# A change to a kernel

A Trainium2 kernel in raw Bass. Each change is traced through the code before it is run; then its result is given, and at the end why.

## The inputs

From the reference program:

~~~python
D_MODEL = 1024
BATCH = 1
SEQ = 512
DEPTH = 1
D_CONV = D_MODEL
CONV_A_WIDTH = 31
D_RNN = 1536
N_RNN_HEADS = 16
RNN_HEAD_DIM = D_RNN // N_RNN_HEADS
CONV_B_WIDTH = 4
LRU_C = 8.0
D_FF = 4 * D_MODEL
EPS = 1e-6
SPLITS = (D_CONV, D_CONV, D_RNN, D_RNN, D_MODEL, D_MODEL)
D_IN = sum(SPLITS)
DEPTH_2 = 2
N_A_LAYERS = DEPTH_2 // 2
N_B_LAYERS = DEPTH_2 - N_A_LAYERS
HGRN_EXPAND = 128
HGRN_HEADS = D_MODEL // HGRN_EXPAND
HGRN_DK = HGRN_EXPAND
HGRN_DV = D_MODEL // HGRN_HEADS
HGRN_CHUNK = 64
MLA_HEADS = 16
MLA_NOPE = 128
MLA_ROPE = 64
MLA_V = 128
MLA_Q_LORA = 256
MLA_KV_LORA = 256
ROPE_THETA = 10000.0
QBLOCK = 128
D_FF_2 = 4 * D_MODEL
_drawn_inputs = setup_inputs
def setup_inputs(seed=0):
    out = dict(first_inputs(seed))
    for name, value in second_inputs(seed + 1).items():
        if name != "x":
            out[name + "_2"] = value
    return out
def setup_inputs(seed=0):
    import zlib
    import numpy as np
    out = dict(_drawn_inputs(seed))
    spreads = {}
    factors = {'g_mix': 4.281,
     'conv_a_b': 2.858,
     'ln_g': 5.279,
     'ln_b': 6.024,
     'b_rg_a': 8.0,
     'b_rg_x': 8.0,
     'g_mlp': 2.754,
     'hgrn_norm_2': 3.411,
     'hgrn_g_norm_2': 4.615,
     'mla_norm_2': 8.0,
     'mla_q_norm_2': 8.0,
     'kv_in_norm_2': 8.0,
     'kv_norm_2': 8.0,
     'final_norm_2': 8.806,
     'mlp_norm_2': 3.877}
    for name, (base, spread) in spreads.items():
        noise = np.random.default_rng([zlib.crc32(name.encode()), seed]).standard_normal(out[name].shape)
        drawn = base * np.exp(spread * noise) if base else spread * noise
        out[name] = __import__('jax').numpy.asarray(drawn.astype(out[name].dtype))
    for name, factor in factors.items():
        out[name] = (out[name] * factor).astype(out[name].dtype)
    return out
~~~

## The kernel

This version passes the check below. Parts that the changes do not touch are left out, as marked.

~~~python
from contextlib import ExitStack
import numpy as np
import concourse.bass as bass
from concourse import mybir
P = 128
T = 512
TB = T // P
D = 1024
KD = D // P
D_RNN = 1536
RT = D_RNN // P
TAPS_A = 31
# ... lines 13 to 19 left out
SCALE = float(NOPE + ROPE) ** -0.5
# ... lines 21 to 53 left out
def build_program(nc, a, out):
    ctx = ExitStack()
    with ctx:
        top = [nc.sbuf_base + (-nc.sbuf_base) % 32]
        def place(name, shape, dt, at=None):
# ... lines 59 to 63 left out
        def sem(name):
            return ctx.enter_context(nc.semaphore(name))
        raw, _ = place("raw", [P, 2, 2048], F32)
        w_hi, _ = place("w_hi", [P, 2, 2048], F32R)
        w_lo, _ = place("w_lo", [P, 2, 2048], F32R)
        vec, _ = place("vec", [P, N_COLUMNS], F32)
        ident, _ = place("ident", [P, P], F32)
        ones, _ = place("ones", [P, P], F32)
        small, _ = place("small", [P, 128], F32)
        tmp, a_tmp = place("tmp", [P, 4, T], F32)
        rst, a_rst = place("rst", [P, 2, T], F32)
        X, _ = place("X", [P, KD, T], F32)
        XH, a_xh = place("XH", [P, KD, T], F32R)
        XL, _ = place("XL", [P, KD, T], F32R)
        S = top[0]
        TILE = T * 4
        x_tm, _ = place("x_tm", [P, TB, D], F32, S)
        CO, _ = place("CO", [P, KD, T], F32, S)
        LR, _ = place("LR", [P, 6, T], F32, S)
        MH, _ = place("MH", [P, KD, T], F32R, S)
        V, _ = place("V", [P, RT, T], F32, S + 8 * TILE)
        VGH, _ = place("VGH", [P, RT, T], F32R, S + 8 * TILE)
        G, _ = place("G", [P, RT, T], F32, S + 20 * TILE)
        VGL, _ = place("VGL", [P, RT, T], F32R, S + 20 * TILE)
        XBR, _ = place("XBR", [P, RT, 4 + T], F32, S + 20 * TILE)
        SBG, _ = place("SBG", [P, KD, T], F32, S + 32 * TILE)
        ML, _ = place("ML", [P, KD, T], F32R, S + 32 * TILE)
        GA, _ = place("GA", [P, KD, T], F32, S + 40 * TILE)
        M, _ = place("M", [P, KD, T], F32, S + 40 * TILE)
        PAD = TAPS_A - 1
        UP, _ = place("UP", [P, 2, PAD + T], F32, a_tmp + 2 * TILE)
        VH, _ = place("VH", [P, 3, T], F32R, a_tmp)
        VL, _ = place("VL", [P, 3, T], F32R, a_tmp + 3 * TILE)
        assert a_rst == a_tmp + 4 * TILE
        at_end = S + 48 * TILE
        FH, _ = place("FH", [P, KD, T], F32R, S)
        FL, _ = place("FL", [P, KD, T], F32R, S + KD * TILE)
        base = S
        OH, _ = place("OH", [P, KD, T], F32R, base)
        OL, _ = place("OL", [P, KD, T], F32R, base + 8 * TILE)
# ... lines 104 to 118 left out
        AH, _ = place("AH", [P, HEADS_M, T], F32R, a_xh)
        AL, _ = place("AL", [P, HEADS_M, T], F32R, S)
        base = S + 16 * TILE
        KN, _ = place("KN", [P, 4, T], F32, base)
        QN, _ = place("QN", [P, 4, T], F32, base + 4 * TILE)
        VT, _ = place("VT", [P, TB, 512], F32, base + 8 * TILE)
        TRIANGLE = TB * (TB + 1) // 2 * P
        PM, _ = place("PM", [P, 2, TRIANGLE], F32, base + 12 * TILE)
        PT, _ = place("PT", [P, TRIANGLE], F32, base + 17 * TILE)
        QR, _ = place("QR", [P, 4, T], F32, base + 20 * TILE)
        KR, _ = place("KR", [P, T], F32, base + 24 * TILE)
# ... lines 130 to 133 left out
        CKH, _ = place("CKH", [P, 2, T], F32R, base + 28 * TILE)
        CKL, _ = place("CKL", [P, 2, T], F32R, base + 30 * TILE)
        CQH, _ = place("CQH", [P, 2, T], F32R, a_tmp)
        CQL, _ = place("CQL", [P, 2, T], F32R, a_tmp + 2 * TILE)
        CK, _ = place("CK", [P, 4, T], F32, S + 8 * TILE)
        XH2, _ = place("XH2", [P, KD, T], F32R, base)
        XL2, _ = place("XL2", [P, KD, T], F32R, base + 8 * TILE)
# ... lines 141 to 143 left out
        ps = ctx.enter_context(nc.psum_tensor("ps", [P, 8, T], F32))
        raw_in = [sem("raw_in_0"), sem("raw_in_1")]
        hi_done = sem("hi_done")
        lo_done = sem("lo_done")
        halves = sem("halves")
        band_in = sem("band_in")
        band_zero = sem("band_zero")
        parts_in = sem("parts_in")
        consts_in = sem("consts_in")
        x_in = sem("x_in")
        out_done = sem("out_done")
        S_ = {}
        def s_(name):
            if name not in S_:
                S_[name] = sem(name)
            return S_[name]
        taken_over = {
            "a_exp": ("lru_b", RT), "a_mask": ("lru_e", RT), "a_max": ("lru_iv", RT), "a_nmax": ("lru_m", RT),
            "a_pm": ("lru_m1", RT), "a_pt": ("lru_r", RT), "a_ptc": ("lru_s", RT), "a_pv": ("lru_t", RT),
            "a_qk": ("lru_x", RT), "a_rs": ("vg_hi", RT), "ah_done": ("vg_t", RT), "al_done": ("vh_done", RT),
            "kn_done": ("vl_done", RT), "qn_done": ("gb_zz", RT), "qr_a": ("gb_p", RT),
# ... lines 165 to 189 left out
        def sig(n, what):
            return s_(kind_of[n] + "_" + what)
        def at(n, what, value):
            stages = kinds[kind_of[n]]
            return sig(n, what), value + sum(signals(m, what) for m in stages[:stages.index(n)])
        def half_at(c, j=1):
            return 2 * c + (5 + j)
        def col(name, k=0, n=1):
            return vec[:, COLUMN[name] + k:COLUMN[name] + k + n]
        def dcol(name, k):
            return vec[:, bass.ds(k + COLUMN[name], 1)]
# ... lines 201 to 203 left out
        def w1(t, s, kt):
            v = t[:, s, 0:kt * P].rearrange("p (k n) -> p k n", k=kt)
            return [v[:, k] for k in range(kt)]
        def rows(b):
            return slice(b * (b + 1) // 2 * P, (b + 1) * (b + 2) // 2 * P)
        class Count:
            def __init__(self, eng, name):
                self.eng, self.sem, self.at = eng, s_(name), 0
            def put(self, instruction):
                instruction.then_inc(self.sem, 1)
                self.at = self.at + 1
                return self.at
            def wait(self, value=None):
                self.eng.wait_ge(self.sem, self.at if value is None else value)
        def inverse_act(act, n, width, dst=None):
            act.activation(rst[:, 0], ps[:, 7], ACT.Ln, bias=col("eps"), scale=1.0 / width).then_inc(sig(n, "ln"), 1)
# ... lines 220 to 234 stand in the diff
                    act.activation(XH[:, k], tmp[:, 2 + k % 2], ACT.Copy).then_inc(sig(n, "hi"), 1)
# ... lines 236 to 242 stand in the diff
                dve.wait_ge(*at(n, "inv", 1))
            for k in range(KD + 1):
                if k < KD:
                    if split and k >= 2:
                        dve.wait_ge(*at(n, "lo", k - 1))
                    dve.scalar_tensor_tensor(tmp[:, 2 + k % 2] if split else X[:, k], X[:, k],
                                             col(gain, off + k), rst[:, 1], ALU.mult, ALU.mult)\
                        .then_inc(sig(n, "t"), 1)
                if split and k >= 1:
                    dve.wait_ge(*at(n, "hi", k))
                    dve.tensor_tensor(XL[:, k - 1], tmp[:, 2 + (k - 1) % 2], XH[:, k - 1].bitcast(F32),
                                      ALU.subtract).then_inc(sig(n, "lo"), 1)
        def scaled_act(act, n, ready, gain, off=0, xh=XH):
            for k in range(KD):
                act.wait_ge(*ready(k))
                act.activation(xh[:, k], X[:, k], ACT.Copy, scale=col(gain, off + k)).then_inc(sig(n, "hi"), 1)
# ... lines 259 to 265 left out
        def scaled_dve(dve, n, gain, off=0, xh=XH, xl=XL):
            for k in range(KD):
                dve.wait_ge(*at(n, "hi", k + 1))
                dve.scalar_tensor_tensor(xl[:, k], X[:, k], col(gain, off + k), xh[:, k].bitcast(F32), ALU.mult,
                                         ALU.subtract).then_inc(sig(n, "lo"), 1)
        def squares_dve(dve, n):
            for k in range(1, KD):
                dve.wait_ge(*at(n, "sq", k + 1))
                if k >= 2:
                    dve.wait_ge(*at(n, "add", k - 1))
                dve.tensor_tensor(rst[:, 0], rst[:, 0] if k >= 2 else tmp[:, 0], tmp[:, k % 4], ALU.add)\
                    .then_inc(sig(n, "add"), 1)
            dve.wait_ge(*at(n, "inv", 1))
        def squares_pe(pe, n):
            pe.wait_ge(*at(n, "add", KD - 1))
            pe.matmul(ps[:, 7], ones[:], rst[:, 0], start=True, stop=True).then_inc(sig(n, "mean"), 1)
# ... lines 282 to 290 stand in the diff
            def load8(c, s, w, col0, row0=0, waited=False):
                if not waited:
                    slot_free(c)
                v = raw[:, s].rearrange("p (k n) -> p k n", k=8)
                for h in range(2):
                    sp.dma_start(v[:, 4 * h:4 * h + 4],
                                 w[bass.ds(row0 + 512 * h, 512), bass.ds(col0, 256)]
# ... lines 298 to 415 left out
        def _(pool):
            pool.sem_inc(lo_done, 2)
# ... lines 418 to 428 left out
                    split_lo(2 * i + s, s)
        @block.scalar
        def _(act):
            def split_hi(c, s):
# ... lines 433 to 449 stand in the diff
                    for j in range(4):
                        act.wait_ge(halves, half_at(2 * i + c + j // 2, j % 2))
                        act.activation(dst[:, bass.ds(4 * i + j, 1), off:off + T], ps[:, j:j + 1], func,
                                       bias=dcol("b_in", 4 * i + bias + j)).then_inc(ev, 1)
                        if j % 2:
                            split_hi(2 * i + c + j // 2 + 2, j // 2)
            columns("xb", 3, XBR, ACT.Identity, 2 * KD, 4)
            c = FIRST["ug"]
            with act.Fori(0, 4) as i:
                for j in range(4):
                    act.wait_ge(halves, half_at(2 * i + c + j // 2, j % 2))
                    act.activation((CO, GA)[j // 2][:, bass.ds(2 * i + j % 2, 1)], ps[:, j:j + 1],
                                   (ACT.Identity, ACT.Sigmoid)[j // 2],
                                   bias=dcol("b_in", 2 * i + KD * (j // 2) + j % 2)).then_inc(ev, 1)
# ... lines 464 to 470 left out
            for k in range(KD):
# ... lines 472 to 474 left out
                act.activation(tmp[:, k % 4], CO[:, k], ACT.Square).then_inc(s_("xc_sq"), 1)
            def gelu_act(g):
                for j in range(3):
                    if g:
                        act.wait_ge(s_("gb_g"), 3 * g - 2 + j)
                    act.wait_ge(ev, 4 + 28 + 3 * g + j + 1)
                    act.activation(ps[:, 4 + j], G[:, 3 * g + j], ACT.Square).then_inc(s_("gb_zz"), 1)
                for j in range(3):
                    act.wait_ge(s_("gb_p"), 3 * g + j + 1)
                    act.activation(ps[:, 4 + j], ps[:, 4 + j], ACT.Tanh, scale=0.7978845608028654)\
                        .then_inc(s_("gb_th"), 1)
            c = FIRST["sa"]
            act.wait_ge(s_("u_done"), KD)
            for i in range(2):
                for j in range(4):
                    act.wait_ge(halves, half_at(2 * i + c + j // 2, j % 2))
                    act.activation(M[:, 4 * i + j], ps[:, j], ACT.Sigmoid, bias=col("b_in", 40 + 4 * i + j))\
# ... lines 492 to 541 stand in the diff
                    act.wait_ge(s_("m_done"), 4 * i + j + 5)
                    act.activation(MH[:, bass.ds(4 * i + j, 1)], M[:, bass.ds(4 * i + j, 1)], ACT.Copy)\
                        .then_inc(s_("mh_done"), 1)
                    split_hi(4 * i + c + j + 2, j % 2)
# ... lines 546 to 670 left out
            with act.Fori(0, 4) as i:
# ... lines 672 to 685 left out
                def exps(h):
                    for b in range(TB):
                        act.wait_ge(*att("a_nmax", 16 * i + 4 * h + b + 1))
                        act.wait_ge(*att("a_pt", 16 * i + 4 * h + b + 1))
                        act.activation(PM[:, h % 2, rows(b)], ps[:, b, 0:(b + 1) * P], ACT.Exp,
                                       bias=small[:, 100 + b:101 + b], scale=SCALE,
# ... lines 692 to 697 left out
                def out_hi(h):
                    act.wait_ge(*att("a_pv", 4 * i + h + 2))
                    act.activation(AH[:, bass.ds(4 * i + h, 1)], ps[:, 6:7], ACT.Copy).then_inc(att("ah_done", 0)[0], 1)
# ... lines 701 to 710 left out
            norm_act(act, "n_fin1", lambda k: at("mlp2", "dn", 28 + k + 1), split=False)
            for g in range(TB * 2):
                act.wait_ge(s_("y_turned"), g + 1)
                act.activation(y_tm[:, g // 2, (g % 2) * 512:(g % 2) * 512 + 512], ps[:, g % 4], ACT.Copy)\
                    .then_inc(s_("y_out"), 1)
        @block.vector
        def _(dve):
            dve.memset(XBR[:, :, 0:4], 0.0).then_inc(s_("pads"), 1)
            dve.wait_ge(consts_in, 48)
            lam = Count(dve, "lam_abs")
            chain = Count(dve, "chain")
            nl, ab, e, sm = small[:, 0:12], small[:, 12:24], small[:, 24:36], small[:, 36:48]
            zz, rr, ch = small[:, 48:60], small[:, 72:84], small[:, 60:72]
            lam.put(dve.tensor_scalar(nl, col("lam", 0, 12), -1.0, None, ALU.mult))
            lam.wait()
            lam.put(dve.tensor_tensor(ab, nl, col("lam", 0, 12), ALU.max))
            norm_dve(dve, "n_mix", "g_mix")
# ... lines 728 to 749 left out
            ev = s_("z_evac")
# ... lines 751 to 769 left out
            with dve.Fori(0, 4) as i:
# ... lines 771 to 775 left out
                for tap in range(TAPS_A):
                    for n in range(2):
# ... lines 778 to 785 left out
                        else:
                            dve.wait_ge(cs, base + 2 * (tap - 2) + n + 1)
                            dve.scalar_tensor_tensor(acc, src, w, acc, ALU.mult, ALU.add).then_inc(cs, 1)
                for n in range(2):
                    t = bass.ds(2 * i + n, 1)
                    dve.wait_ge(cs, base + 2 * (TAPS_A - 1) + n + 1)
                    dve.tensor_tensor(CO[:, t], CO[:, t], tmp[:, n:n + 1], ALU.add).then_inc(cs, 1)
                dve.wait_ge(cs, base + 2 * TAPS_A + 2)
            dve.wait_ge(s_("mu_done"), 1)
            for k in range(KD):
                dve.tensor_tensor(CO[:, k], CO[:, k], rst[:, 1], ALU.subtract).then_inc(s_("xc_done"), 1)
            for k in range(1, KD):
                dve.wait_ge(s_("xc_sq"), k + 1)
                if k >= 2:
                    dve.wait_ge(s_("xc_add"), k - 1)
# ... lines 801 to 806 stand in the diff
                    dve.tensor_scalar(w, w, 0.044715, 1.0, ALU.mult, ALU.add).then_inc(s_("gb_q"), 1)
                for j in range(3):
                    w = ps[:, 4 + j]
                    dve.wait_ge(s_("gb_q"), 3 * g + j + 1)
                    dve.tensor_tensor(w, w, G[:, 3 * g + j], ALU.mult).then_inc(s_("gb_p"), 1)
                for j in range(3):
# ... lines 813 to 874 stand in the diff
            c = FIRST["bo"]
            with dve.Fori(0, 2) as i:
                for j in range(4):
                    t = bass.ds(4 * i + j, 1)
                    dve.wait_ge(halves, half_at(4 * i + c + j))
# ... lines 880 to 882 left out
                    dve.tensor_tensor(M[:, t], M[:, t], SBG[:, t], ALU.add).then_inc(s_("m_done"), 1)
                    dve.wait_ge(s_("mh_done"), 4 * i + j + 1)
                    dve.tensor_tensor(ML[:, t], M[:, t], MH[:, t].bitcast(F32), ALU.subtract).then_inc(s_("ml_done"), 1)
            def residual(n, c, per, banks_free):
                xs = sig(n, "x")
                dve.wait_ge(*banks_free)
                dve.sem_inc(xs, 4)
# ... lines 890 to 906 left out
                            dve.tensor_tensor(t2, t, t, ALU.mult).then_inc(sig(n, "sq"), 1)
# ... lines 908 to 932 left out
            for k in range(KD):
                dve.wait_ge(*at("n_hg", "hi", k + 1))
                dve.scalar_tensor_tensor(XL[:, k], X[:, k], small[:, 48 + k:49 + k], XH[:, k].bitcast(F32), ALU.mult,
                                         ALU.subtract).then_inc(sig("n_hg", "lo"), 1)
            for k in range(1, KD):
                for n, acc in enumerate((HZ, HF)):
                    dve.wait_ge(s_("f_sq"), 2 * k + n + 1)
                    if k >= 2:
                        dve.wait_ge(s_("f_add"), 2 * (k - 2) + n + 1)
                    dve.tensor_tensor(acc[:], acc[:] if k >= 2 else tmp[:, 2 * n], tmp[:, 2 * n + k % 2], ALU.add)\
                        .then_inc(s_("f_add"), 1)
            dve.wait_ge(consts_in, 48 + 32)
            mk = HE[:, 0:2].rearrange("p l t -> p (l t)")
            dve.tensor_copy(masks[:, 0:7 * 256].rearrange("p (l c t) -> p l c t", l=7, c=TB),
                            mk[:, 0:7 * 64].rearrange("p (l c t) -> p l c t", l=7, c=1).to_broadcast([P, 7, TB, 64]))\
                .then_inc(s_("h_ready"), 1)
            dve.tensor_copy(masks[:, 7 * 256:9 * 256].rearrange("p (c t) -> p c t", c=TB),
                            mk[:, 7 * 64:MASK_COLUMNS].rearrange("p (c t) -> p c t", c=1).to_broadcast([P, TB, P]))\
                .then_inc(s_("h_ready"), 1)
            dve.wait_ge(s_("lb_done"), 1)
            dve.tensor_scalar(small[:, 112:120], small[:, 88:96], -1.0, 1.0, ALU.mult, ALU.add).then_inc(s_("h_ready"), 1)
# ... lines 954 to 958 left out
            dve.tensor_tensor(rst[:, 1], rst[:, 1], rst[:, 0], ALU.mult).then_inc(s_("f_sums"), 1)
# ... lines 960 to 982 left out
            def decays_dve(h, n):
# ... lines 984 to 998 left out
                last = b4[:, :, P - 1:P].to_broadcast([P, TB, P])
                dve.tensor_tensor(HKD[:, n].rearrange("p (c t) -> p c t", t=P), last, b4, ALU.subtract)\
                    .then_inc(s_("h_kd_arg"), 1)
                for l, m in enumerate(LEVELS):
                    bv = b.rearrange("p (g u t) -> p g u t", u=2, t=m)
                    ev = HE[:, l].rearrange("p (g u t) -> p g u t", u=2, t=m)
# ... lines 1005 to 1011 left out
            def decayed_dve(h, n):
# ... lines 1013 to 1017 left out
                for l, m in enumerate(LEVELS):
                    ev = HE[:, l].rearrange("p (g u t) -> p g u t", u=2, t=m)
# ... lines 1020 to 1058 left out
            for k in range(KD):
                dve.scalar_tensor_tensor(X[:, k], X[:, k], col("g_final", k), rst[:, 0], ALU.mult, ALU.mult)\
                    .then_inc(chain.sem, 1)
# ... lines 1062 to 1064 left out
            head_dve(6, 0)
            head_dve(7, 1, more=False)
            residual("hwo", FIRST["hwo"], 2, (s_("ho_done"), HEADS_H))
            scaled("n_mlp1", "mlp_norm_2")
            mlp_dve("mlp1")
# ... lines 1070 to 1079 stand in the diff
                    dve.scalar_tensor_tensor(CK[:, 2 + k], CK[:, k], col(gain, k), inv, ALU.mult, ALU.mult)\
                        .then_inc(sig(n, "t"), 1)
                for k in range(2):
# ... lines 1083 to 1089 stand in the diff
            dve.wait_ge(consts_in, 48 + 32 + 64)
            dve.wait_ge(s_("kr_raw"), 1)
            dve.wait_ge(*at("ckv", "lo", 2))
            kc = chain
            dve.wait_ge(s_("kr_swap"), 1)
            kc.put(dve.tensor_tensor(tmp[:, 2], ps[:, 3], sin_t[:], ALU.mult))
            kc.put(dve.tensor_tensor(KR[:], QR[:, 2], cos_t[:], ALU.mult))
# ... lines 1097 to 1103 stand in the diff
            dve.sem_inc(att("al_done", 0)[0], 1)
            with dve.Fori(0, 4) as i:
                for h in range(2):
                    dve.wait_ge(*att("qr_raw", 2 * i + h + 1))
                    dve.wait_ge(*att("qr_swap", 2 * i + h + 1))
                    dve.tensor_tensor(rst[:, 0], ps[:, 6 + h], sin_t[:], ALU.mult).then_inc(att("qr_a", 0)[0], 1)
                    dve.tensor_tensor(QR[:, h], QR[:, 2 + h], cos_t[:], ALU.mult).then_inc(att("qr_a", 0)[0], 1)
                    dve.wait_ge(*att("qr_a", 4 * i + 2 * h + 2))
                    dve.tensor_tensor(QR[:, h], QR[:, h], rst[:, 0], ALU.add).then_inc(att("qr_done", 0)[0], 1)
                    dve.wait_ge(*att("qr_done", 2 * i + h + 1))
                def row_max(h):
                    for b in range(TB):
# ... lines 1116 to 1118 left out
                        dve.tensor_tensor(dg, dg, neg_t[:], ALU.add).then_inc(att("a_mask", 0)[0], 1)
# ... lines 1120 to 1135 left out
                for h in range(4):
# ... lines 1137 to 1140 left out
                    dve.tensor_tensor(AL[:, bass.ds(4 * i + h, 1)], ps[:, 6:7], AH[:, bass.ds(4 * i + h, 1)].bitcast(F32),
                                      ALU.subtract).then_inc(att("al_done", 0)[0], 1)
            residual("mwo", FIRST["mwo"], 1, att("al_done", 1 + HEADS_M))
            scaled("n_mlp2", "mlp_norm_2", 8, XH2, XL2)
            mlp_dve("mlp2")
            norm_dve(dve, "n_fin1", "final_norm_2", split=False)
# ... lines 1147 to 1155 stand in the diff
                    mm = pe.transpose(ps[:, k % 4, b * P:(b + 1) * P], x_tm[:, b, k * P:(k + 1) * P], ident[:])
                mm.then_inc(s_("x_turned"), 1)
            def product(dst, his, los, xh, xl, start=True, stop=True):
                n = len(his)
                for k in range(n):
                    pe.matmul(dst, his[k], xh[k], start=start and k == 0, stop=False)
                    pe.matmul(dst, his[k], xl[k], start=False, stop=False)
                    mm = pe.matmul(dst, los[k], xh[k], start=False, stop=stop and k == n - 1)
                return mm
# ... lines 1165 to 1171 left out
            def tiles(t, n=KD, first=0):
                return [t[:, first + k] for k in range(n)]
            def chunk_in(c):
                pe.wait_ge(lo_done, c + 3)
            def half8(s, n, bank, xh, xl):
                product(ps[:, bank], w8(w_hi, s, n), w8(w_lo, s, n), tiles(xh), tiles(xl)).then_inc(halves, 1)
            def pair(s, bank, xh, xl, ready=None):
                h = [w8(w_hi, s, n) for n in range(2)]
                l = [w8(w_lo, s, n) for n in range(2)]
                for k in range(KD):
                    if ready is not None:
                        pe.wait_ge(*ready(k))
                    for n in range(2):
                        dst = ps[:, bank + n]
                        pe.matmul(dst, h[n][k], xh[:, k], start=k == 0, stop=False)
                        pe.matmul(dst, h[n][k], xl[:, k], start=False, stop=False)
# ... lines 1188 to 1193 stand in the diff
                    for j in range(2):
                        chunk_in(2 * i + c + j)
                        pe.wait_ge(*ev(4 * i + 2 * j + 2))
                        if j == 0 and ready is not None:
                            pair(0, 0, xh, xl, ready)
                        else:
                            half8(j, 0, 2 * j, xh, xl)
# ... lines 1201 to 1212 left out
            for i in range(2):
                for j in range(2):
                    chunk_in(2 * i + c + j)
                    pe.wait_ge(s_("z_evac"), 48 + 4 * i + 2 * j + 2)
                    half8(j, 0, 2 * j, XH, XL)
                    half8(j, 1, 2 * j + 1, XH, XL)
                if i == 0:
                    pe.wait_ge(s_("xc_add"), KD - 1)
                    pe.matmul(ps[:, 7], ones[:], rst[:, 0], start=True, stop=True).then_inc(s_("var_mm"), 1)
            c = FIRST["yaband"]
# ... lines 1223 to 1235 stand in the diff
                        wt = [[t[:, 1, (7 * gate + n) * P:(7 * gate + n + 1) * P] for n in ks] for t in (w_hi, w_lo)]
# ... lines 1237 to 1255 stand in the diff
            def mlp_pe(n, xh, xl):
                c = FIRST[n]
                def up(q, i, first=False):
                    for j in range(2):
                        chunk_in(8 * q + 2 * i + c + j)
# ... lines 1261 to 1366 left out
            def one_tile(c, s, bank, XH=XH, XL=XL):
                chunk_in(c)
                h, l = w1(w_hi, s, 8), w1(w_lo, s, 8)
                product(ps[:, bank], h[:4], l[:4], tiles(XH, 4), tiles(XL, 4), stop=False).then_inc(halves, 1)
                product(ps[:, bank], h[4:], l[4:], tiles(XH, 4, 4), tiles(XL, 4, 4), start=False).then_inc(halves, 1)
            def small_norm_pe(n):
                for k in range(2):
                    pe.wait_ge(*at(n, "sq", k + 1))
                    mm = pe.matmul(ps[:, 7], ones[:], tmp[:, k], start=k == 0, stop=k == 1)
                mm.then_inc(sig(n, "mean"), 1)
# ... lines 1377 to 1389 stand in the diff
            pe.sem_inc(att("a_pt", 0)[0], 8)
            pe.sem_inc(att("a_pv", 0)[0], 1)
            with pe.Fori(0, 4) as i:
                def part(t, s, at, k, step, n):
                    return [t[:, s, at + q * step:at + q * step + n] for q in range(k)]
                chunk_in(2 * i + c)
# ... lines 1396 to 1399 left out
                mm.then_inc(halves, 1)
# ... lines 1401 to 1403 left out
                mm.then_inc(halves, 1)
# ... lines 1405 to 1489 left out
def pack_vectors(inputs):
    cols = []
# ... lines 1492 to 1500 left out
    return np.ascontiguousarray(np.concatenate(cols, axis=1))
# ... lines 1502 to 1520 left out
~~~

## The check

Each version is built for the chip and then run in the instruction-level simulator with its race detector on. The run must end, and the outputs must be finite and agree with the reference within bounds. A version can fail by a data race, a semaphore race, a deadlock, NaN or inf, wrong values, a read of memory that it has not written, or a refusal by the build. The simulator fills memory that was never written with NaN and refuses most reads of bytes that still belong to an earlier tile. The race detector takes semaphore waits and drains, with what follows from them, as order. Queue order serves between TensorE's matmuls and transposes, except in the row-tile case below; on another engine it does not order a compute instruction's write after an earlier compute instruction's read, whatever the distance. It also counts as data races, when nothing orders them, two engines on one PSUM bank and 32-partition quadrant, reads included; two matmuls from different row tiles of one tiling mode into one bank and quadrant; and two Pool instructions in which different Q7 cores both read or both write the same 16 partitions, the cores being counted from each operand's start partition. A wait on an engine's compute instruction covers its earlier compute instructions. Most reads of SBUF or PSUM bytes last written under another tensor's name are refused, padding included.

## Change 1, to the kernel above

~~~diff
--- before.py
+++ after.py
@@ -220,15 +220,16 @@
             act.wait_ge(*at(n, "ln", 1))
             act.activation(rst[:, 1] if dst is None else dst, rst[:, 0], ACT.Exp, scale=-0.5)\
                 .then_inc(sig(n, "inv"), 1)
-        def norm_act(act, n, ready, split=True, squares=True):
-            if squares:
-                for k in range(KD):
-                    act.wait_ge(*ready(k))
-                    if k >= 2:
-                        act.wait_ge(*at(n, "mean", k - 1))
-                    act.activation(tmp[:, k % 2], X[:, k], ACT.Square).then_inc(sig(n, "sq"), 1)
-                act.wait_ge(*at(n, "mean", KD))
-                inverse_act(act, n, D)
+        def norm_act(act, n, ready, split=True, first=None):
+            for k in range(KD):
+                act.wait_ge(*ready(k))
+                if k >= 4:
+                    act.wait_ge(*at(n, "mean", k - 3))
+                act.activation(tmp[:, k % 4], X[:, k], ACT.Square).then_inc(sig(n, "sq"), 1)
+            if first is not None:
+                first()
+            act.wait_ge(*at(n, "mean", KD))
+            inverse_act(act, n, D)
             if split:
                 for k in range(KD):
                     act.wait_ge(*at(n, "t", k + 1))
@@ -236,7 +237,7 @@
         def norm_pe(pe, n):
             for k in range(KD):
                 pe.wait_ge(*at(n, "sq", k + 1))
-                pe.matmul(ps[:, 7], ones[:], tmp[:, k % 2], start=k == 0, stop=k == KD - 1)\
+                pe.matmul(ps[:, 7], ones[:], tmp[:, k % 4], start=k == 0, stop=k == KD - 1)\
                     .then_inc(sig(n, "mean"), 1)
         def norm_dve(dve, n, gain, off=0, split=True, invert=True):
             if invert:
@@ -282,9 +283,11 @@
         block = ctx.enter_context(nc.Block())
         @block.sync
         def _(sp):
-            sp.dma_start(x_tm[:], a["x"].rearrange("b (t p) d -> p (b t) d", p=P)).then_inc(x_in, 16)
+            sp.dma_start(ident[:], a["ident"]).then_inc(consts_in, 16)
+            for h in range(2):
+                cols = slice(h * 512, h * 512 + 512)
+                sp.dma_start(x_tm[:, :, cols], a["x"][:, :, cols].rearrange("b (t p) d -> p (b t) d", p=P)).then_inc(x_in, 16)
             sp.dma_start(vec[:], a["vectors"]).then_inc(consts_in, 16)
-            sp.dma_start(ident[:], a["ident"]).then_inc(consts_in, 16)
             sp.dma_start(ones[:], a["ones"]).then_inc(consts_in, 16)
             def slot_free(c):
                 sp.wait_ge(lo_done, c + 1)
@@ -433,17 +436,15 @@
                 act.wait_ge(raw_in[s], 16 * (c - s) + 32)
                 act.wait_ge(halves, 2 * c + 2)
                 act.activation(w_hi[:, s], raw[:, s], ACT.Copy).then_inc(hi_done, 1)
-            split_hi(0, 0)
-            split_hi(1, 1)
-            act.wait_ge(consts_in, 48)
             for k in range(KD):
                 act.wait_ge(s_("x_turned"), k + 1)
                 act.activation(X[:, k], ps[:, k % 4], ACT.Copy).then_inc(s_("x_fm"), 1)
-            norm_act(act, "n_mix", lambda k: (s_("x_fm"), k + 1))
+            act.wait_ge(consts_in, 48)
+            act.sem_inc(s_("z_evac"), 4)
+            norm_act(act, "n_mix", lambda k: (s_("x_fm"), k + 1), first=lambda: (split_hi(0, 0), split_hi(1, 1)))
             act.wait_ge(s_("lam_abs"), 2)
             act.activation(small[:, 24:36], small[:, 12:24], ACT.Exp, scale=-1.0).then_inc(s_("lam_e"), 1)
             ev = s_("z_evac")
-            act.sem_inc(ev, 4)
             def columns(stage, iters, dst, func, bias, off=0):
                 c = FIRST[stage]
                 with act.Fori(0, iters) as i:
@@ -492,50 +493,48 @@
                         .then_inc(ev, 1)
                     if j % 2:
                         split_hi(2 * i + c + j // 2 + 2, j // 2)
-                        gelu_act(2 * i + j // 2)
+                        for g in {(0, 0): (0,), (0, 1): (1, 2), (1, 0): (3,), (1, 1): ()}[i, j // 2]:
+                            gelu_act(g)
                 if i == 0:
                     act.wait_ge(s_("var_mm"), 1)
                     act.activation(rst[:, 0], ps[:, 7], ACT.Ln, bias=col("eps"), scale=1.0 / D)\
                         .then_inc(s_("ln_inv"), 1)
                     act.wait_ge(s_("ln_inv"), 1)
                     act.activation(rst[:, 1], rst[:, 0], ACT.Exp, scale=-0.5).then_inc(s_("ln_inv"), 1)
+                    for k in range(KD):
+                        act.wait_ge(s_("ln_y"), k + 1)
+                        if k >= 4:
+                            act.wait_ge(s_("ln_u"), k - 3)
+                        act.activation(tmp[:, k % 4], CO[:, k], ACT.Sigmoid, bias=col("ln_b", k)).then_inc(s_("ln_sg"), 1)
             act.wait_ge(halves, half_at(c + 3))
             for k in range(KD):
-                act.wait_ge(s_("ln_y"), k + 1)
-                act.activation(tmp[:, 2 + k % 2], tmp[:, k % 2], ACT.Sigmoid, bias=col("ln_b", k))\
-                    .then_inc(s_("ln_sg"), 1)
                 act.wait_ge(s_("ln_u"), k + 1)
-                act.activation(XH[:, k], tmp[:, 2 + k % 2], ACT.Copy).then_inc(s_("uh_done"), 1)
+                act.activation(XH[:, k], CO[:, k], ACT.Copy).then_inc(s_("uh_done"), 1)
             c = FIRST["yaband"]
             act.wait_ge(s_("ch_done"), 2)
             act.wait_ge(s_("ul_done"), KD)
             with act.Fori(0, 4) as i:
-                for j in range(3):
-                    act.wait_ge(halves, half_at(2 * i + c - 1))
-                    act.activation(VH[:, j], V[:, bass.ds(3 * i + j, 1)], ACT.Copy).then_inc(s_("vh_done"), 1)
                 split_hi(2 * i + c + 2, 0)
-                for j in range(3):
-                    act.wait_ge(halves, half_at(2 * i + c + 1))
-                    act.wait_ge(s_("lru_done"), 3 * i + 3)
-                    act.activation(LR[:, j], ps[:, j], ACT.Sigmoid, bias=dcol("b_rg_a", 3 * i + j))\
-                        .then_inc(s_("lru_r"), 1)
+                act.wait_ge(halves, half_at(2 * i + c + 1))
+                act.wait_ge(s_("lru_done"), 3 * i + 3)
                 for j in range(3):
                     act.activation(LR[:, 3 + j], ps[:, 3 + j], ACT.Sigmoid, bias=dcol("b_rg_x", 3 * i + j))\
                         .then_inc(s_("lru_x"), 1)
                 for j in range(3):
+                    act.activation(LR[:, j], ps[:, j], ACT.Sigmoid, bias=dcol("b_rg_a", 3 * i + j))\
+                        .then_inc(s_("lru_r"), 1)
+                for j in range(3):
                     act.wait_ge(s_("lru_r"), 3 * i + j + 1)
-                    act.activation(ps[:, j], LR[:, j], ACT.Tanh, scale=small[:, bass.ds(3 * i + 60 + j, 1)])\
+                    act.wait_ge(s_("lru_iv"), 3 * i + j + 1)
+                    act.activation(LR[:, 3 + j], LR[:, j], ACT.Tanh, scale=small[:, bass.ds(3 * i + 60 + j, 1)])\
                         .then_inc(s_("lru_t"), 1)
+                for j in range(3):
                     act.wait_ge(s_("lru_t"), 3 * i + j + 1)
                     act.activation(LR[:, j], LR[:, j], ACT.Exp, scale=small[:, bass.ds(3 * i + 24 + j, 1)])\
                         .then_inc(s_("lru_e"), 1)
                 for j in range(3):
-                    act.activation(ps[:, j], ps[:, j], ACT.Sqrt, scale=-1.0).then_inc(s_("lru_s"), 1)
+                    act.activation(LR[:, 3 + j], LR[:, 3 + j], ACT.Sqrt, scale=-1.0).then_inc(s_("lru_s"), 1)
                 split_hi(2 * i + c + 3, 1)
-                for j in range(3):
-                    act.wait_ge(s_("vg_t"), 3 * i + j + 1)
-                    act.activation(VGH[:, bass.ds(3 * i + j, 1)], G[:, bass.ds(3 * i + j, 1)], ACT.Copy)\
-                        .then_inc(s_("vg_hi"), 1)
             c = FIRST["bo"]
             with act.Fori(0, 2) as i:
                 for j in range(4):
@@ -801,6 +800,15 @@
                 dve.tensor_tensor(rst[:, 0], rst[:, 0] if k >= 2 else tmp[:, 0], tmp[:, k % 4], ALU.add)\
                     .then_inc(s_("xc_add"), 1)
             for g in range(RT // 3):
+                if g == 3:
+                    dve.wait_ge(s_("ln_inv"), 2)
+                    for k in range(KD):
+                        dve.scalar_tensor_tensor(CO[:, k], CO[:, k], col("ln_g", k), rst[:, 1], ALU.mult, ALU.mult)\
+                            .then_inc(s_("ln_y"), 1)
+                    for k in range(KD):
+                        dve.wait_ge(s_("ln_sg"), k + 1)
+                        dve.scalar_tensor_tensor(CO[:, k], CO[:, k], col("ln_b", k), tmp[:, k % 4], ALU.add, ALU.mult)\
+                            .then_inc(s_("ln_u"), 1)
                 for j in range(3):
                     w = ps[:, 4 + j]
                     dve.wait_ge(s_("gb_zz"), 3 * g + j + 1)
@@ -813,62 +821,62 @@
                     dve.wait_ge(s_("gb_th"), 3 * g + j + 1)
                     dve.scalar_tensor_tensor(G[:, 3 * g + j], ps[:, 4 + j], 1.0, G[:, 3 * g + j], ALU.add, ALU.mult)\
                         .then_inc(s_("gb_g"), 1)
-            dve.wait_ge(s_("ln_inv"), 2)
-            for k in range(KD + 1):
-                if k < KD:
-                    if k >= 2:
-                        dve.wait_ge(s_("ln_u"), k - 1)
-                    dve.scalar_tensor_tensor(tmp[:, k % 2], CO[:, k], col("ln_g", k), rst[:, 1], ALU.mult, ALU.mult)\
-                        .then_inc(s_("ln_y"), 1)
-                if k >= 1:
-                    dve.wait_ge(s_("uh_done"), k)
-                    dve.tensor_tensor(XL[:, k - 1], tmp[:, 2 + (k - 1) % 2], XH[:, k - 1].bitcast(F32), ALU.subtract)\
-                        .then_inc(s_("ul_done"), 1)
-                if k < KD:
-                    dve.wait_ge(s_("ln_sg"), k + 1)
-                    if k >= 2:
-                        dve.wait_ge(s_("ul_done"), k - 1)
-                    dve.scalar_tensor_tensor(tmp[:, 2 + k % 2], tmp[:, k % 2], col("ln_b", k), tmp[:, 2 + k % 2],
-                                             ALU.add, ALU.mult).then_inc(s_("ln_u"), 1)
             c = FIRST["yaband"]
-            dve.wait_ge(s_("ul_done"), KD)
             dve.sem_inc(s_("lru_done"), 3)
             dve.sem_inc(s_("ma_done"), 2)
-            with dve.Fori(0, 4) as i:
+            for k in range(KD):
+                dve.wait_ge(s_("uh_done"), k + 1)
+                dve.tensor_tensor(XL[:, k], CO[:, k], XH[:, k].bitcast(F32), ALU.subtract).then_inc(s_("ul_done"), 1)
+            def gate_input(i):
+                for j in range(3):
+                    dve.tensor_copy(VH[:, j:j + 1], V[:, bass.ds(3 * i + j, 1)]).then_inc(s_("vh_done"), 1)
+                for j in range(3):
+                    dve.wait_ge(s_("vh_done"), 3 * i + j + 1)
+                    dve.tensor_tensor(VL[:, j:j + 1], V[:, bass.ds(3 * i + j, 1)], VH[:, j:j + 1].bitcast(F32),
+                                      ALU.subtract).then_inc(s_("vl_done"), 1)
+            def group(i, last=False):
                 tiles = [(j, bass.ds(3 * i + j, 1), 3 * i + j + 1) for j in range(3)]
-                for j, t, n in tiles:
-                    dve.wait_ge(s_("vh_done"), n)
-                    dve.tensor_tensor(VL[:, j:j + 1], V[:, t], VH[:, j:j + 1].bitcast(F32), ALU.subtract)\
-                        .then_inc(s_("vl_done"), 1)
                 for j in range(2):
                     dve.wait_ge(halves, half_at(2 * i + c, j))
                     m = M[:, bass.ds(2 * i + j, 1)]
                     dve.tensor_tensor(m, m, ps[:, 6 + j:7 + j], ALU.mult).then_inc(s_("ma_done"), 1)
+                dve.wait_ge(halves, half_at(2 * i + c + 1))
+                if not last:
+                    gate_input(i + 1)
                 for j, t, n in tiles:
                     dve.wait_ge(s_("lru_x"), n)
-                    dve.tensor_tensor(LR[:, 3 + j:4 + j], LR[:, 3 + j:4 + j], V[:, t], ALU.mult).then_inc(s_("lru_iv"), 1)
+                    dve.wait_ge(s_("vl_done"), n)
+                    dve.tensor_tensor(V[:, t], LR[:, 3 + j:4 + j], V[:, t], ALU.mult).then_inc(s_("lru_iv"), 1)
                 for j, t, n in tiles:
                     dve.wait_ge(s_("lru_e"), n)
                     dve.wait_ge(s_("lru_s"), n)
-                    dve.scalar_tensor_tensor(ps[:, j], LR[:, j], 1.0, ps[:, j], ALU.add, ALU.mult).then_inc(s_("lru_m"), 1)
+                    dve.scalar_tensor_tensor(LR[:, 3 + j], LR[:, j], 1.0, LR[:, 3 + j], ALU.add, ALU.mult)\
+                        .then_inc(s_("lru_m"), 1)
                 for j, t, n in tiles:
                     dve.wait_ge(s_("lru_m"), n)
-                    dve.memset(ps[:, j, 0:1], 1.0).then_inc(s_("lru_m1"), 1)
+                    dve.memset(LR[:, 3 + j, 0:1], 1.0).then_inc(s_("lru_m1"), 1)
                 for j, t, n in tiles:
                     dve.wait_ge(s_("lru_m1"), n)
                     dve.wait_ge(s_("lru_iv"), n)
-                    dve.tensor_tensor(LR[:, 3 + j], LR[:, 3 + j], ps[:, j], ALU.mult).then_inc(s_("lru_b"), 1)
+                    dve.tensor_tensor(V[:, t], V[:, t], LR[:, 3 + j:4 + j], ALU.mult).then_inc(s_("lru_b"), 1)
                 for j, t, n in tiles:
                     dve.wait_ge(s_("lru_b"), n)
-                    dve.wait_ge(s_("vl_done"), n)
-                    dve.tensor_tensor_scan(V[:, t].rearrange("p a t -> p (a t)"), LR[:, j], LR[:, 3 + j], 0.0,
-                                           ALU.mult, ALU.add).then_inc(s_("lru_done"), 1)
+                    v = V[:, t].rearrange("p a t -> p (a t)")
+                    dve.tensor_tensor_scan(v, LR[:, j], v, 0.0, ALU.mult, ALU.add).then_inc(s_("lru_done"), 1)
                 for j, t, n in tiles:
                     dve.wait_ge(s_("lru_done"), 3 * i + j + 4)
                     dve.scalar_tensor_tensor(G[:, t], G[:, t], 0.5, V[:, t], ALU.mult, ALU.mult).then_inc(s_("vg_t"), 1)
                 for j, t, n in tiles:
+                    dve.wait_ge(s_("vg_t"), n)
+                    dve.tensor_copy(VGH[:, t], G[:, t]).then_inc(s_("vg_hi"), 1)
+                for j, t, n in tiles:
                     dve.wait_ge(s_("vg_hi"), n)
                     dve.tensor_tensor(VGL[:, t], G[:, t], VGH[:, t].bitcast(F32), ALU.subtract).then_inc(s_("vg_lo"), 1)
+            dve.wait_ge(s_("ln_u"), KD)
+            gate_input(0)
+            with dve.Fori(0, 3) as i:
+                group(i)
+            group(3, last=True)
             dve.wait_ge(s_("vg_lo"), RT)
             dve.sem_inc(s_("m_done"), 4)
             dve.sem_inc(s_("yb_evac"), 4)
@@ -1070,10 +1078,10 @@
             scaled_dve(dve, "n_kv", "kv_in_norm_2")
             squares_dve(dve, "n_kv")
             scaled_dve(dve, "n_mla", "mla_norm_2", 0, XH2, XL2)
-            def small_copy(n, ready):
+            def small_copy(n, ready, bank):
                 for k in range(2):
                     dve.wait_ge(halves, ready[k])
-                    dve.tensor_tensor(CK[:, k], ps[:, k], rst[:, 1], ALU.mult).then_inc(sig(n, "c"), 1)
+                    dve.tensor_tensor(CK[:, k], ps[:, bank + k], rst[:, 1], ALU.mult).then_inc(sig(n, "c"), 1)
             def small_norm_dve(n, gain, hi, lo, inv):
                 dve.wait_ge(*at(n, "inv", 1))
                 for k in range(2):
@@ -1083,7 +1091,7 @@
                     dve.wait_ge(*at(n, "hi", k + 1))
                     dve.tensor_tensor(lo[:, k], CK[:, 2 + k], hi[:, k].bitcast(F32), ALU.subtract).then_inc(sig(n, "lo"), 1)
             c = FIRST["kvq"]
-            small_copy("ckv", [half_at(c, 0), half_at(c, 1)])
+            small_copy("ckv", [half_at(c, 0), half_at(c, 1)], 0)
             dve.wait_ge(halves, half_at(c + 1))
             dve.tensor_tensor(QR[:, 2], ps[:, 2], rst[:, 1], ALU.mult).then_inc(s_("kr_raw"), 1)
             small_norm_dve("ckv", "kv_norm_2", CKH, CKL, tmp[:, 3])
@@ -1097,7 +1105,7 @@
             kc.wait()
             kc.put(dve.tensor_tensor(KR[:], KR[:], tmp[:, 2], ALU.add))
             kc.wait()
-            small_copy("cq", [half_at(c + 2), half_at(c + 3)])
+            small_copy("cq", [half_at(c + 2), half_at(c + 3)], 4)
             dve.wait_ge(*at("cq", "c", 2))
             small_norm_dve("cq", "mla_q_norm_2", CQH, CQL, rst[:, 1])
             dve.wait_ge(*at("cq", "lo", 2))
@@ -1147,9 +1155,9 @@
         @block.tensor
         def _(pe):
             pe.sem_inc(halves, 4)
-            pe.wait_ge(consts_in, 48)
-            pe.wait_ge(x_in, 16)
+            pe.wait_ge(consts_in, 16)
             for k in range(KD):
+                pe.wait_ge(x_in, 16 + 16 * (k // 4))
                 if k >= 4:
                     pe.wait_ge(s_("x_fm"), k - 3)
                 for b in range(TB):
@@ -1188,6 +1196,7 @@
                         mm = pe.matmul(dst, l[n][k], xh[:, k], start=False, stop=k == KD - 1)
                         if k == KD - 1:
                             mm.then_inc(halves, 1)
+            pe.wait_ge(consts_in, 48)
             norm_pe(pe, "n_mix")
             def plain(c, iters, ev, xh, xl, ready=None):
                 with pe.Fori(0, iters) as i:
@@ -1223,13 +1232,14 @@
             pe.wait_ge(s_("ln_inv"), 1)
             pe.wait_ge(s_("z_evac"), 4 + 56)
             pe.wait_ge(s_("gb_g"), RT)
-            with pe.Fori(0, 4) as i:
+            def ya_band(i, i_after=None):
                 chunk_in(2 * i + c)
                 pe.wait_ge(s_("ma_done"), 2 * i + 2)
                 pair(0, 6, XH, XL, lambda k: (s_("ul_done"), k + 1))
                 chunk_in(2 * i + c + 1)
                 pe.wait_ge(s_("vl_done"), 3 * i + 3)
-                pe.wait_ge(s_("lru_done"), 3 * i + 3)
+                if i_after is not None:
+                    pe.wait_ge(*i_after(i))
                 for gate in range(2):
                     for o in range(3):
                         ks = [n for n, (r, q) in enumerate(BAND) if q == o]
@@ -1237,19 +1247,32 @@
                         mm = product(ps[:, 3 * gate + o], wt[0], wt[1],
                                      [VH[:, BAND[n][0]] for n in ks], [VL[:, BAND[n][0]] for n in ks])
                     mm.then_inc(halves, 1)
+            ya_band(0)
+            with pe.Fori(1, 4) as i:
+                ya_band(i, lambda i: (s_("lru_r"), 3 * i))
             def single(c, kt, ev, xh, xl, banks=(0, 1, 2, 3), ready=None):
                 with pe.Fori(0, 2) as i:
-                    for j in range(4):
-                        chunk_in(4 * i + c + j)
-                        pe.wait_ge(*ev(4 * i + j + 1))
-                        h, l = w1(w_hi, j % 2, kt), w1(w_lo, j % 2, kt)
-                        for k in range(kt):
-                            if ready is not None and j == 0:
+                    for pair_ in range(2):
+                        if pair_ == 0 and ready is not None:
+                            for j in range(2):
+                                chunk_in(4 * i + c + j)
+                                pe.wait_ge(*ev(4 * i + j + 1))
+                            for k in range(kt):
                                 pe.wait_ge(*ready(k))
-                            mm = product(ps[:, banks[j]], h[k:k + 1], l[k:k + 1], [xh[:, k]], [xl[:, k]],
-                                         start=k == 0, stop=k == kt - 1)
-                            if k in (kt // 2 - 1, kt - 1):
-                                mm.then_inc(halves, 1)
+                                for j in range(2):
+                                    mm = product(ps[:, banks[j]], [w1(w_hi, j, kt)[k]], [w1(w_lo, j, kt)[k]], [xh[:, k]],
+                                                 [xl[:, k]], start=k == 0, stop=k == kt - 1)
+                                    if k == kt - 1:
+                                        mm.then_inc(halves, 2)
+                            continue
+                        for j in (2 * pair_, 2 * pair_ + 1):
+                            chunk_in(4 * i + c + j)
+                            pe.wait_ge(*ev(4 * i + j + 1))
+                            h, l = w1(w_hi, j % 2, kt), w1(w_lo, j % 2, kt)
+                            n = kt // 2
+                            product(ps[:, banks[j]], h[:n], l[:n], tiles(xh, n), tiles(xl, n), stop=False).then_inc(halves, 1)
+                            product(ps[:, banks[j]], h[n:], l[n:], tiles(xh, n, n), tiles(xl, n, n), start=False)\
+                                .then_inc(halves, 1)
             pe.wait_ge(s_("ma_done"), 2 + KD)
             single(FIRST["bo"], RT, lambda v: (s_("yb_evac"), v), VGH, VGL, BO_BANKS, lambda k: (s_("vg_lo"), k + 1))
             plain(FIRST["wo"], 2, lambda v: at("wo", "x", v), MH, ML, lambda k: (s_("ml_done"), k + 1))
@@ -1377,13 +1400,13 @@
             pe.wait_ge(*at("mlp1", "dn", 36))
             one_tile(c + 1, 1, 2)
             squares_pe(pe, "n_kv")
+            pe.wait_ge(*at("n_mla", "lo", KD))
+            one_tile(c + 2, 0, 4, XH2, XL2)
             small_norm_pe("ckv")
             pe.wait_ge(consts_in, 48 + 32 + 64)
             pe.wait_ge(s_("kr_raw"), 1)
             pe.matmul(ps[:, 3], swap_t[:], QR[:, 2], start=True, stop=True).then_inc(s_("kr_swap"), 1)
-            pe.wait_ge(*at("n_mla", "lo", KD))
-            one_tile(c + 2, 0, 0, XH2, XL2)
-            one_tile(c + 3, 1, 1, XH2, XL2)
+            one_tile(c + 3, 1, 5, XH2, XL2)
             small_norm_pe("cq")
             c = FIRST["att"]
             pe.wait_ge(*at("cq", "lo", 2))
~~~

### Trace

1. Hunks in order:
   - `norm_act`/`norm_pe`: squares rotate over four `tmp` tiles; `squares` becomes `first`.
   - SP preamble: `ident` first, `x` as two DMAs on `x_in`, then `vec`, `ones` on `consts_in`.
   - ACT start: `split_hi` moves into `first`; `z_evac` +4 moves.
   - ACT sa and yaband: gelu order, `ln_sg` reads `CO`, `LR` replaces PSUM, the `VH`/`VGH` copies leave.
   - DVE: the LN work enters the gelu loop at g == 3; `gate_input`, `group`, peeled last trip; `small_copy` gets `bank`.
   - PE: `consts_in` 16, `x_in` 16 then 32; `ya_band` peeled; `single` interleaved with `then_inc(halves, 2)`; kvq reordered on banks 4, 5.

2. Squares. ACT writes `tmp[:, k % 4]` and for k >= 4 waits `at(n, "mean", k - 3)`. At k = 4 that is mean 1, so the matmul on tile 0 is done; at k = 7 mean 4, tile 3 free. PE reads the same `k % 4`. DVE's `tmp[:, 2 + k % 2]` write follows `at(n, "inv", 1)`, which follows mean 8. Rotation closes. For `n_fin1`, who last used tiles 2 and 3 lies in left-out MLP lines. Both printed calls of `norm_act` use valid arguments.

3. SP preamble. Issue order is now `ident` (consts_in +16), `x` columns 0-511 (x_in +16), `x` columns 512-1023 (x_in +16), `vec` (consts_in +16), `ones` (consts_in +16). No wait stands between these issues. Before, PE waited `consts_in` 48, the sum of all three, and `x_in` 16, the only DMA. Now PE runs `pe.wait_ge(consts_in, 16)` and, for k = 0 to 3, `pe.wait_ge(x_in, 16 + 16 * (k // 4))` = 16; for k = 4 to 7 it is 32.

4. Question: does `x_in` >= 16 mean columns 0-511 have landed? Two DMAs each add 16 in parts to `x_in`, both in flight. The Trainium skill's DMA page says each participating SDMA engine posts its own +1, completion is not FIFO per issuing engine, and that with two DMAs sharing one semaphore a wait for the first's count can pass on the second's early completions. For example, 12 engines of the first half plus 4 of the second give 16, while partitions of columns 0-511 are still missing. PE then transposes `x_tm[:, b, 0:128]` in the k = 0 trip. The wait can be met by different increments. The 32 wait is the total and is sound.

5. The same question for `consts_in` >= 16: `ident`, `vec`, `ones` all add to it, none waiting for another. Sixteen may come from a mixture, so `ident[:]` in the first transpose is not guarded either. Here nothing delays `vec` and `ones` until PE has passed the wait. By contrast `raw_in` is waited at 32 for both of a slot's DMAs, and the consts waits of 48 are full sums of the first three. The fault stands in both waits, at the first instructions of PE.

6. ACT start. `split_hi(0, 0)` waits `halves` 2 and slot 1 waits 4; PE's `sem_inc(halves, 4)` meets both. From ACT, PE's norm matmuls need only `sq`, issued before `first()`. No cycle. `z_evac` has ACT as its printed incrementer, only earlier.

7. sa and LN. DVE does g = 0, 1, 2 then waits `ln_inv` 2. ACT, in i = 0, runs gelu 0, 1, 2 and then the `var_mm` part. `var_mm` follows `xc_add` 7, which DVE did before g = 0. Then `ln_y` k+1 comes from DVE, and ACT's `ln_sg` 4 waits `ln_u` 1, which DVE issues after `ln_sg` 1. No deadlock. `tmp[:, k % 4]` had its last `xc_add` reads before `var_mm`. `CO[:, k]` is rewritten by `ln_u` after `ln_sg` k+1, the last read of y. Closed.

8. yaband memory. `LR` lies on `CO` tiles 0 to 5; ACT waits `ul_done` 8 before the first `LR` write, so DVE's reads of `CO` are over. `VH` and `VL` lie on `tmp` and `rst`; DVE waits `ln_u` 8 before `gate_input(0)`, after `ln_sg` 8 and all reads of `rst[:, 1]`. For trip 1, `gate_input(1)` writes `VH` after `half_at(2 * 0 + c + 1)`, when PE has read trip 0. `V` is overwritten by `lru_iv` only after `vl_done` n and after `halves` has been waited. Closed.

9. yaband order. `Tanh` into `LR[:, 3 + j]` waits `lru_iv` 3i+j+1, the last read of that tile. `Sqrt` follows the `lru_t` waits in the `Exp` loop. DVE's `lru_m` waits `lru_e` and `lru_s`. The next trip's sigmoids wait `lru_done` 3i+3: at i = 1 that is 6, meaning 3 seeded plus 3 scans, after every `LR` read of trip 0. PE for i >= 1 waits `lru_r` 3i; the x sigmoids precede the r sigmoids on ACT, and a wait covers earlier instructions, so banks 0-5 are drained. Banks 6, 7 wait `ma_done`. Counts `vh_done` and `vg_hi` still end at 12, as `taken_over` expects. Closed.

10. `single`. For pair 0 with `ready`, banks of j = 0 and 1 are interleaved and each last matmul adds 2 to `halves`; the total per tile stays 2. DVE in bo waits full `half_at(4 * i + c + j)`, so no half wait is missed. The Trainium skill's overview lists compute semaphores as incrementing by 1, which leaves some doubt about a matmul adding 2; the Bass wording says "Can increment by 1", and no builder check is printed that refuses 2. This remains a minor risk of a refusal.

11. kvq. `one_tile(c + 2, 0, 4, XH2, XL2)` now precedes `small_norm_pe("ckv")`, with `small_copy("cq", ..., 4)` reading banks 4 and 5, consistent. It needs `lo_done` for chunk c + 2; whether ACT splits that chunk before its ckv squares is in left-out lines. No finding is drawn.

12. Weighing. The certain fault on the printed lines is the partial wait on a shared DMA semaphore: `x_in` 16 with 32 coming, `consts_in` 16 with 48 coming. It is met at the start of PE, before all later doubts. The memory symptom would be a read of unlanded bytes, but the cause and first report should be the semaphore wait that different increments can meet. The forecast is a semaphore race.

Verdict before the run: it fails with a semaphore race (chance of passing: 20 in 100).

### Result

The version failed with a semaphore race.

~~~text
SemaphoreRace: PE (I-6763) waits for semaphore $108 consts_in >= 16, which can be met by SP (I-123) (incremented it to 16) and also by SP (I-127) (incremented it to 48): on hardware the wait may pass after either.
~~~

## Trying a fix

Step 5 found this: PE's `consts_in` >= 16 stands while SP's I-123 and I-127 are unordered; 48 is the three-DMA total. Step 4's `x_in` 16 has the same slip. Each wait needs a full sum; regrouping DMAs supplies it without another semaphore or SP stall.

~~~diff
--- before.py
+++ after.py
@@ -284,8 +284,9 @@
         @block.sync
         def _(sp):
-            sp.dma_start(ident[:], a["ident"]).then_inc(consts_in, 16)
+            sp.dma_start(ident[:], a["ident"]).then_inc(x_in, 16)
             for h in range(2):
                 cols = slice(h * 512, h * 512 + 512)
-                sp.dma_start(x_tm[:, :, cols], a["x"][:, :, cols].rearrange("b (t p) d -> p (b t) d", p=P)).then_inc(x_in, 16)
+                sp.dma_start(x_tm[:, :, cols], a["x"][:, :, cols].rearrange("b (t p) d -> p (b t) d", p=P))\
+                    .then_inc((x_in, consts_in)[h], 16)
             sp.dma_start(vec[:], a["vectors"]).then_inc(consts_in, 16)
             sp.dma_start(ones[:], a["ones"]).then_inc(consts_in, 16)
@@ -1156,8 +1157,8 @@
         def _(pe):
             pe.sem_inc(halves, 4)
-            pe.wait_ge(consts_in, 16)
+            pe.wait_ge(x_in, 32)
             for k in range(KD):
-                pe.wait_ge(x_in, 16 + 16 * (k // 4))
                 if k >= 4:
+                    pe.wait_ge(consts_in, 48)
                     pe.wait_ge(s_("x_fm"), k - 3)
                 for b in range(TB):
~~~

`x_in` 32 is `ident` plus the first half of `x`; `consts_in` 48 is the second half, `vec` and `ones`. Both are complete sums, and later `consts_in` totals stay the same. PE alone is seen to use `ident`; a left-out user relying on `consts_in` would lose its guard. The larger risks are hidden faults: the matmul increment of 2, and the kvq order against left-out ACT splits. A pass is somewhat more likely than not. Chance of passing: 66 in 100.

The patched version passed the check.

The pass confirms the cause and its cure: `x_in` 32 and `consts_in` 48 are now the full sums of the preamble, though the patched version was not run on a chip. It gives up one overlap: from k = 4 PE waits for `vec` and `ones` too. The later `pe.wait_ge(consts_in, 48)` before `norm_pe` is now redundant. The hidden faults that the forecast feared did not appear.

## Why change 1 failed

The deciding rule is the one on the Trainium skill's DMA page: while several unordered DMAs are in flight on one semaphore, a wait for only part of their sum does not show that a given transfer has landed. Before the change PE waited for such full sums, which protected `ident` and `x_tm`. A chip can be harmed: the page reports stale partitions read on trn2 in this pattern. This kernel was not run there.

The trace in hindsight. The forecast before the run was right. Step 5 decided it, and step 4 found the same pattern in `x_in`, which no message names; the patched version removes both partial waits. Step 7 has a slip of index: the `ln_sg` that waits `ln_u` 1 is the one at k = 4, which is the fifth; its conclusion stands. Step 10's doubt about a matmul that adds 2 to `halves` did not come true: the patched version keeps that line and passes. Step 11 left open the split of chunk `c + 2`, which stands in left-out lines, and step 2 left open who last used the `tmp` tiles before `n_fin1`; the patched version changes neither, so the check accepts them.

To carry over. When a change leaves a wait at only part of the sum that several unordered DMAs add to one semaphore, whether it lowers the wait, as on `consts_in`, or adds a DMA, as on `x_in`, check whether the other DMAs can meet it; a partial count identifies no particular transfer.
